# A change to a kernel

A Trainium2 kernel in raw Bass. Each change is traced through the code before it is run; then its result is given, and at the end why.

## The inputs

From the reference program:

~~~python
D_MODEL = 2048
BATCH = 1
SEQ = 256
DEPTH = 1
ATTN_WIDTH = D_MODEL // 2
CONV_WIDTH = D_MODEL - ATTN_WIDTH
D_MIX = ATTN_WIDTH + CONV_WIDTH
DIFF_HEAD_DIM = 64
N_DIFF_HEADS = ATTN_WIDTH // (2 * DIFF_HEAD_DIM)
CONV_KERNEL = 31
Q_BLOCK = 128
PEER_HEADS = 8
PEER_KEYS = 128
N_EXPERTS = PEER_KEYS * PEER_KEYS
PEER_TOPK = 16
PEER_KEY_DIM = 256
PEER_TOK_BLOCK = 64
EPS = 1e-6
IN_COLS = 3 * ATTN_WIDTH + 2 * CONV_WIDTH
kernel_name = "hybrid_diffattn_conformer_peer_block"
_drawn_inputs = setup_inputs
def setup_inputs(seed: int = 0) -> dict:
    key = jax.random.key(seed)
    ks = jax.random.split(key, 24)
    D = D_MODEL
    f32 = jnp.float32
    nrm = lambda k, shape, s: jax.random.normal(k, shape, f32) * s
    gain = lambda k, shape: 1.0 + nrm(k, shape, 0.05)
    return {
        "x": nrm(ks[0], (BATCH, SEQ, D), 1.0),
        "c": nrm(ks[1], (BATCH, D), 1.0),
        "w_ada": nrm(ks[2], (DEPTH, D, 6 * D), 0.2 * D ** -0.5),
        "b_ada": nrm(ks[3], (DEPTH, 6 * D), 0.01),
        "g_pre_mix": gain(ks[4], (DEPTH, D)),
        "g_post_mix": gain(ks[5], (DEPTH, D)),
        "g_pre_ffn": gain(ks[6], (DEPTH, D)),
        "g_post_ffn": gain(ks[7], (DEPTH, D)),
        "w_in": nrm(ks[8], (DEPTH, D, IN_COLS), D ** -0.5),
        "lambda_q1": nrm(ks[9], (DEPTH, DIFF_HEAD_DIM), 0.1),
        "lambda_k1": nrm(ks[10], (DEPTH, DIFF_HEAD_DIM), 0.1),
        "lambda_q2": nrm(ks[11], (DEPTH, DIFF_HEAD_DIM), 0.1),
        "lambda_k2": nrm(ks[12], (DEPTH, DIFF_HEAD_DIM), 0.1),
        "g_subln": gain(ks[13], (DEPTH, 2 * DIFF_HEAD_DIM)),
        "conv_w": nrm(ks[14], (DEPTH, CONV_KERNEL, CONV_WIDTH), CONV_KERNEL ** -0.5),
        "conv_b": nrm(ks[15], (DEPTH, CONV_WIDTH), 0.01),
        "conv_ln_g": gain(ks[16], (DEPTH, CONV_WIDTH)),
        "conv_ln_b": nrm(ks[17], (DEPTH, CONV_WIDTH), 0.01),
        "w_out": nrm(ks[18], (DEPTH, D_MIX, D), D_MIX ** -0.5),
        "peer_wq": nrm(ks[19], (DEPTH, D, PEER_HEADS * PEER_KEY_DIM), D ** -0.5),
        "peer_k1": nrm(ks[20], (DEPTH, PEER_KEYS, PEER_KEY_DIM // 2), (PEER_KEY_DIM // 2) ** -0.5),
        "peer_k2": nrm(ks[21], (DEPTH, PEER_KEYS, PEER_KEY_DIM // 2), (PEER_KEY_DIM // 2) ** -0.5),
        "peer_u": nrm(ks[22], (DEPTH, N_EXPERTS, D), D ** -0.5),
        "peer_v": nrm(ks[23], (DEPTH, N_EXPERTS, D), (PEER_HEADS * PEER_TOPK) ** -0.5),
    }
def setup_inputs(seed=0):
    import zlib
    import numpy as np
    out = dict(_drawn_inputs(seed))
    spreads = {}
    factors = {'g_pre_mix': 3.672,
     'g_post_mix': 4.355,
     'g_post_ffn': 8.0,
     'lambda_q1': 8.0,
     'lambda_k1': 8.0,
     'lambda_k2': 31.777,
     'g_subln': 5.113,
     'conv_b': 8.0,
     'conv_ln_g': 5.733,
     'conv_ln_b': 8.0,
     'lambda_q2': 2.778}
    for name, (base, spread) in spreads.items():
        noise = np.random.default_rng([zlib.crc32(name.encode()), seed]).standard_normal(out[name].shape)
        drawn = base * np.exp(spread * noise) if base else spread * noise
        out[name] = __import__('jax').numpy.asarray(drawn.astype(out[name].dtype))
    for name, factor in factors.items():
        out[name] = (out[name] * factor).astype(out[name].dtype)
    return out
~~~

## The kernel

This version passes the check below. Parts that the changes do not touch are left out, as marked.

~~~python
from contextlib import ExitStack
import math
import concourse.bass as bass
from concourse import mybir
P = 128
D = 2048
T = 256
KC = D // P
HEADS = 8
HEAD_DIM = 64
# ... lines 11 to 18 stand in the diff
EPS = 1e-6
LAMBDA_INIT = 0.8 - 0.6 * math.exp(-0.3 * 0)
# ... lines 21 to 23 left out
LOWEST = -3e38
RAW = 4
UNIT = 1024
UCH = UNIT // P
IN_BLOCKS = 40
# ... lines 29 to 62 stand in the diff
F32R = mybir.dt.float32r
U32 = mybir.dt.uint32
# ... lines 65 to 72 stand in the diff
        def sb(name, shape, dt=F32):
            return ctx.enter_context(nc.sbuf_tensor(name, shape, dt))
        def sem(name):
            return ctx.enter_context(nc.semaphore(name))
# ... lines 77 to 79 left out
        def region(start, *shape):
            n = int(math.prod(shape))
            v = big[:, start:start + n]
            if len(shape) == 2:
                v = v.rearrange("p (a b) -> p a b", b=shape[1])
            if len(shape) == 3:
                v = v.rearrange("p (a b c) -> p a b c", b=shape[1], c=shape[2])
            return v
        xT = region(0, KC, T)
        hT = region(4096, KC, T)
        proj = region(8192, IN_BLOCKS, T)
        convT = region(8192, CONV_CHUNKS, T)
# ... lines 92 to 98 stand in the diff
        oT = region(24832, HEADS, T)
        v_tok = region(26880, 2 * HEADS, P)
# ... lines 101 to 103 left out
        conv_wt = region(31616, CONV_CHUNKS, TAPS)
        conv_v = region(31864, 3, CONV_CHUNKS)
        lam_in = region(31888, 4, HEAD_DIM)
        stat = region(32144, 2, T)
# ... lines 108 to 114 stand in the diff
        st = region(rt, 2, KEYS)
        st2 = region(rt + 256, 2, KEYS)
        cand = region(rt + 512, TOPK, TOPK)
        cand2 = region(rt + 768, TOPK * TOPK)
        pick_a = region(rt + 1024, TOPK, TOPK)
        pick_b = region(rt + 1280, TOPK, TOPK)
        v16 = region(rt + 1536, 2, TOPK)
        top16 = region(rt + 1568, TOPK)
# ... lines 123 to 132 left out
        raw = sb("raw", [P, RAW, UNIT])
        w_hi = sb("w_hi", [P, 2, UNIT], F32R)
        w_lo = sb("w_lo", [P, 2, UNIT], F32R)
# ... lines 136 to 138 left out
        cT = sb("cT", [P, KC])
        mod_b = sb("mod_b", [P, 6 * KC])
# ... lines 141 to 152 stand in the diff
        sums = [tiny[:, 16:20], tiny[:, 20:24]]
        rcp = [tiny[:, 24:28], tiny[:, 28:32]]
        ps = ctx.enter_context(nc.psum_tensor("ps", [P, 8, 512], F32))
        x_saved = nc.dram_tensor("x_saved", (P, KC * T), F32, kind="Internal").ap()
        landed = [sem(f"landed{j}") for j in range(RAW)]
# ... lines 158 to 171 stand in the diff
        lam_dots, lam_e = sem("lam_dots"), sem("lam_e")
        conv_stat = sem("conv_stat")
        conv_sq_ready, z_ready, y_ready = sem("conv_sq_ready"), sem("z_ready"), sem("y_ready")
        o_sq_ready, o_ss, o_var = sem("o_sq_ready"), sem("o_ss"), sem("o_var")
        o_root, o_spread = sem("o_root"), sem("o_spread")
# ... lines 177 to 179 left out
        gate_in, gate_exp, sel_ready, selT_ready, selT_copied = (sem("gate_in"), sem("gate_exp"),
                                                                 sem("sel_ready"), sem("selT_ready"),
                                                                 sem("selT_copied"))
        oh_ready, oh_used = sem("oh_ready"), sem("oh_used")
        w_evac, w_early, routed = sem("w_evac"), sem("w_early"), sem("routed")
        at_hi, at_lo, ff_copied, out_ready, out_done = (sem("at_hi"), sem("at_lo"), sem("ff_copied"),
                                                        sem("out_ready"), sem("out_done"))
# ... lines 187 to 211 stand in the diff
                        src = src[bass.ds(i * (per // 2) + row, 1), :, half].rearrange("o p n -> (o p) n")
# ... lines 213 to 219 stand in the diff
                with sp.Fori(1, ph.n) as i:
                    bring(ph, i, w, block0)
            sp.wait_ge(at_lo, EXPERT_BLOCKS)
            sp.dma_start(xT.rearrange("p a b -> p (a b)"), x_saved).then_inc(x2_back, 16)
# ... lines 224 to 229 left out
        def _(gp):
# ... lines 231 to 242 left out
            gp.affine_select(out=distm[:, 0:128], in_=distm[:, 0:128], compare_op=ALU.is_ge, fill=FAR, base=0,
                             pattern=[[-1, 128]], channel_multiplier=1).then_inc(consts, 1)
            gp.affine_select(out=distm[:, 128:384], in_=distm[:, 128:384], compare_op=ALU.is_ge, fill=FAR,
                             base=128, pattern=[[-1, 256]], channel_multiplier=1).then_inc(consts, 1)
            gp.memset(head_row, 0.0).then_inc(pool, 1)
            gp.memset(head_col, 0.0).then_inc(pool, 1)
            gp.wait_ge(pool, 5)
            gp.affine_select(out=head_row, in_=head_row, compare_op=ALU.not_equal, fill=1.0, base=0,
# ... lines 251 to 279 stand in the diff
            act.dma_start(cT[:, :], c).then_inc(small_in, 16)
            act.dma_start(mod_b[:, :], b_ada).then_inc(small_in, 16)
            act.dma_start(gv[:, :, :], g_vecs).then_inc(small_in, 16)
            act.dma_start(gsub[:, :], g_subln).then_inc(small_in, 16)
            act.dma_start(conv_wt, conv_w).then_inc(small_in, 16)
# ... lines 285 to 304 left out
            def hi(ph, j, i):
                u, s = ph.u + j, ph.s + ph.nth(j)
                act.wait_ge(landed[u % RAW], at(i, ph.per // RAW * 16, (u // RAW + 1) * 16))
                if s >= 2 or i is not None:
                    act.wait_ge(split_used, at(i, ph.s_per, s - 1))
                act.activation(w_hi[:, s % 2, :], raw[:, u % RAW, :], ACT.Copy).then_inc(hi_ready, 1)
            def chunk(buf, b0, i, per):
                if i is None:
                    return buf[:, b0, :]
                return buf[:, bass.ds(i * per + b0, 1), :].rearrange("p o t -> p (o t)")
            def whole(b0, i, per):
                act.wait_ge(split_used, at(i, 2 * per, 2 * b0 + 2))
            def evac(buf, first_block):
                def put(b0, i, per):
                    whole(b0, i, per)
# ... lines 320 to 328 stand in the diff
            def run(ph, put, start=0, first=False):
                if first:
                    split_and_put(ph, None, put, True)
                    start = 1
# ... lines 333 to 342 stand in the diff
                act.wait_ge(neg_max, h + 1)
# ... lines 344 to 455 left out
        def _(pe):
            def sum_squares(counts):
                for kc in range(KC):
                    pe.wait_ge(sq_ready, counts[kc])
# ... lines 460 to 495 stand in the diff
                            pe.wait_ge(h_ready, chunks[kc])
                        for m, (w, a) in enumerate(((w_hi, a_hi), (w_hi, a_lo), (w_lo, a_hi))):
                            done = pe.matmul(ps[:, b % 2, 0:T], w[:, half, k * P:(k + 1) * P], a[:, kc, :],
                                             start=kc == 0 and m == 0, stop=kc == KC - 1 and m == 2)
                    done.then_inc(split_used, 1)
            def run(ph, chunks=None, after=None):
                if chunks:
                    for n in range(ph.s_per // 2):
                        product(ph, n, None, chunks if n == 0 else None)
                        if after:
                            after(n, None)
                with pe.Fori(1 if chunks else 0, ph.n) as i:
                    for n in range(ph.s_per // 2):
# ... lines 509 to 525 stand in the diff
                if h >= 2:
# ... lines 527 to 532 left out
                    done = pe.matmul(ps[:, bank, 128:384], q[r, 128:256], k[r, :], start=True, stop=True)
# ... lines 534 to 540 stand in the diff
                    pe.wait_ge(vt_copied, n - 1)
                for j in range(4):
# ... lines 543 to 551 stand in the diff
                    done = pe.matmul(ps[:, 7, 0:T], ones[:, :], src[:, ch, :], start=ch == 0,
                                     stop=ch == CONV_CHUNKS - 1)
                done.then_inc(ss_ready, 1)
            for h in range(HEADS):
# ... lines 556 to 569 left out
                pe.matmul(ps[:, 1, 128:256], v_tok[:, 2 * h, :], aT[:, h % 2, 128:256], start=True, stop=False)
# ... lines 571 to 583 stand in the diff
                done = pe.matmul(ps[0:HEADS, 7, 0:T], head_col[:, h, :], o_sq[:, h, :], start=h == 0,
# ... lines 585 to 592 left out
            def mix_sum(b, i):
                pe.wait_ge(sq_ready, at(i, 2, b + 2))
                src = squares[:, b, :] if i is None else \
                    squares[:, bass.ds(i * 2 + b, 1), :].rearrange("p o t -> p (o t)")
                return pe.matmul(ps[:, 7, 0:T], ones[:, :], src, start=i is None and b == 0, stop=False,
                                 skip_group_check=True)
            def behind(n, i):
                if n or i is not None:
# ... lines 601 to 607 stand in the diff
            run(PH_WQ, chunks=[KC + 9 + kc for kc in range(KC)])
            pe.wait_ge(gemm_evac, B_UP)
            pe.wait_ge(small_in, 16 * (N_SMALL + 2))
            for n in range(8):
                if n >= 2:
                    pe.wait_ge(sc_copied, n - 1)
                for j in range(4):
                    r, half = 2 * n + j // 2, j % 2
# ... lines 616 to 629 left out
            def weights(i, j):
# ... lines 631 to 636 left out
                done.then_inc(oh_used, 1)
            pe.wait_ge(selT_copied, 1)
            for j in range(4):
                weights(None, j)
# ... lines 641 to 663 stand in the diff
                            done = pe.matmul(ps[:, dt // 2, (dt % 2) * T:(dt % 2 + 1) * T],
# ... lines 665 to 676 left out
        def _(dve):
            count = [0]
            def link(ins):
                count[0] += 1
                ins.then_inc(vec, 1)
                dve.wait_ge(vec, count[0])
            def bcast_t(v, n=KC):
                return v[:, None, :].to_broadcast([P, n, T])
# ... lines 685 to 691 stand in the diff
                dve.tensor_reduce(lam_sum[:, n:n + 1], lam_in[:, 2 * n, :], AXX, ALU.add).then_inc(lam_dots, 1)
            link(dve.tensor_scalar(gsub[:, :], gsub[:, :], 1.0 - LAMBDA_INIT, None, ALU.mult))
# ... lines 694 to 716 stand in the diff
                link(dve.tensor_tensor(mod[:, a:b, :], ps[:, 6, a * KC:b * KC].rearrange("p (a b) -> p a b", b=KC),
                                       mod_b[:, a * KC:b * KC].rearrange("p (a b) -> p a b", b=KC), ALU.add))
            def scaled(group, g):
                dve.scalar_tensor_tensor(mod[:, group, :], mod[:, group, :], 1.0, gv[:, g, :], ALU.add, ALU.mult)\
                    .then_inc(mod_ready, 1)
            def modulated(scale, n_t, n_h):
# ... lines 723 to 727 left out
                for kc in range(KC):
                    dve.wait_ge(h_made, n_t + kc + 1)
                    dve.tensor_tensor(a_lo[:, kc, :], h_full[:, kc, :], a_hi[:, kc, :].bitcast(F32), ALU.subtract)\
# ... lines 731 to 775 stand in the diff
                    dve.wait_ge(aT_ready, h - 1)
# ... lines 777 to 788 left out
            def head_combine(h):
# ... lines 790 to 796 left out
                for qb, (a, b) in enumerate(((0, 128), (128, 384))):
                    done = dve.scalar_tensor_tensor(p[:, 0, a:b], p[:, 0, a:b], r[:, qb:qb + 1], p[:, 1, a:b],
                                                    ALU.mult, ALU.add)
# ... lines 800 to 808 stand in the diff
                                ps[:, 7 * (n % 2), :].rearrange("p (a b) -> p a b", a=4)).then_inc(vt_copied, 1)
            for h in range(HEADS):
# ... lines 811 to 819 stand in the diff
                    dve.tensor_tensor(convT, convT, bcast_t(stat[:, 0, :], 8), ALU.subtract).then_inc(conv_stat, 1)
            dve.wait_ge(ss_ready, 3)
# ... lines 822 to 831 left out
            for n in range(8):
                dve.wait_ge(h_hi, KC + n + 1)
                if n < 4:
                    dve.wait_ge(y_ready, n + 1)
# ... lines 836 to 845 stand in the diff
            dve.wait_ge(rs_ready, 2)
# ... lines 847 to 859 left out
            with dve.Fori(0, PH_WQ.n) as i:
                for j in range(4):
                    lo(PH_WQ, j, i)
# ... lines 863 to 900 stand in the diff
                dve.tensor_copy(ix16f, ix16[:, :, :])
# ... lines 902 to 958 left out
            def route(b0, i, per):
                dve.wait_ge(gemm_evac, at(i, per, b0 + 1))
                b = b0 - B_UP
                dst = routed_v[:, b, :] if i is None else \
                    routed_v[:, bass.ds(i * per + b, 1), :].rearrange("p o t -> p (o t)")
# ... lines 964 to 981 stand in the diff
                    if j % 2 == 0:
                        src = routed_v[:, j // 2, :] if i is None else \
                            routed_v[:, bass.ds(i * 2 + j // 2, 1), :].rearrange("p o t -> p (o t)")
                        dve.wait_ge(at_hi, at(i, 2, j // 2 + 1))
# ... lines 986 to 1008 left out
def kernel(x, c, w_ada, b_ada, g_pre_mix, g_post_mix, g_pre_ffn, g_post_ffn, w_in, lambda_q1, lambda_k1,
# ... lines 1010 to 1016 left out
    def blocks(w):
# ... lines 1018 to 1024 stand in the diff
        "c": np.ascontiguousarray(columns(c)),
# ... lines 1026 to 1048 left out
~~~

## The check

Each version is built for the chip and then run in the instruction-level simulator with its race detector on. The run must end, and the outputs must be finite and agree with the reference within bounds. A version can fail by a data race, a semaphore race, a deadlock, NaN or inf, wrong values, a read of memory that it has not written, or a refusal by the build. The simulator fills memory that was never written with NaN and refuses most reads of bytes that still belong to an earlier tile.

## Change 1, to the kernel above

~~~diff
--- before.py
+++ after.py
@@ -11,8 +11,6 @@
 TAPS = 31
 PAD = TAPS - 1
 CONV_CHUNKS = 8
-POOL_CONV_CHUNKS = 2
-LOOP_CONV_CHUNKS = 5
 PEER_HEADS = 8
 KEYS = 128
 TOPK = 16
@@ -29,34 +27,42 @@
 BLOCKS = D // P
 EXPERT_BLOCKS = KEYS
 EARLY = 2 * 2 * PEER_HEADS
+def at(i, step, first):
+    return first if i is None else i * step + first
 class Phase:
-    def __init__(self, before, n, pattern, group=None):
-        self.n, self.pattern, self.group = n, pattern, group
+    def __init__(self, before, n, pattern, group=None, row=0):
+        self.n, self.pattern, self.group, self.row = n, pattern, group, row
         self.u = before.u_end if before else 0
-        self.s = before.s_end if before else 0
-        self.a = before.a_end if before else 0
-        self.per, self.s_per, self.a_per = len(pattern), pattern.count("w"), pattern.count("a")
+        self.first = {k: before.end[k] if before else 0 for k in "wpa"}
+        self.per = len(pattern)
+        self.each = {k: pattern.count(k) for k in "wpa"}
         self.u_end = self.u + n * self.per
-        self.s_end = self.s + n * self.s_per
-        self.a_end = self.a + n * self.a_per
+        self.end = {k: self.first[k] + n * self.each[k] for k in "wpa"}
+        self.s, self.s_per, self.s_end = (x["w"] + x["p"] for x in (self.first, self.each, self.end))
         self.block = self.s // 2
     def nth(self, j):
-        return self.pattern[:j].count(self.pattern[j])
-MIXED = "wwaawwaa"
+        same = "a" if self.pattern[j] == "a" else "wp"
+        return sum(k in same for k in self.pattern[:j])
+    def halves(self, n):
+        places = [j for j, k in enumerate(self.pattern) if k != "a"]
+        return places[2 * n:2 * n + 2]
+    def done(self, j, i):
+        kind = self.pattern[j]
+        return at(i, self.each[kind], self.first[kind] + self.pattern[:j].count(kind) + 1)
 PH_SHIFT = Phase(None, KC // 2, "aaaa", 0)
 PH_SCALE = Phase(PH_SHIFT, KC // 2, "aaaa", 1)
-PH_GLU = Phase(PH_SCALE, BLOCKS // 2, MIXED, 2)
-PH_QKV = Phase(PH_GLU, (IN_BLOCKS - BLOCKS) // 2, "wwww")
-PH_ATT = Phase(PH_QKV, KC // 2, "aaaa", 3)
-PH_OUT = Phase(PH_ATT, BLOCKS // 2, MIXED, 4)
+PH_GLU = Phase(PH_SCALE, BLOCKS // 4, "ppaapwaa", 2)
+PH_CONV = Phase(PH_GLU, BLOCKS // 4, "ppaapwaa", 2, PH_GLU.n * 2)
+PH_QKV = Phase(PH_CONV, (IN_BLOCKS - BLOCKS) // 4, "ppappawpapwa", 3)
+PH_ATT = Phase(PH_QKV, (KC - 2 * PH_QKV.n) // 2, "aaaa", 3, PH_QKV.n * 2)
+PH_OUT = Phase(PH_ATT, BLOCKS // 2, "wwaawwaa", 4)
 PH_WQ = Phase(PH_OUT, BLOCKS // 2, "wwww")
-PH_EARLY = Phase(PH_WQ, EARLY // 2, "wwww")
+PH_EARLY = Phase(PH_WQ, EARLY // 2, "pppw")
 PH_GATE = Phase(PH_EARLY, KC // 2, "wwawwawwawwa", 5)
 PH_UP = Phase(PH_GATE, (EXPERT_BLOCKS - EARLY) // 2 - 2 * PH_GATE.n, "wwww")
 PH_DOWN = Phase(PH_UP, EXPERT_BLOCKS // 2, "wwww")
-PHASES = [PH_SHIFT, PH_SCALE, PH_GLU, PH_QKV, PH_ATT, PH_OUT, PH_WQ, PH_EARLY, PH_GATE, PH_UP, PH_DOWN]
-KIND = [(kind, ph.s + i * ph.s_per + ph.nth(j) if kind == "w" else ph.a + i * ph.a_per + ph.nth(j))
-        for ph in PHASES for i in range(ph.n) for j, kind in enumerate(ph.pattern)]
+PHASES = [PH_SHIFT, PH_SCALE, PH_GLU, PH_CONV, PH_QKV, PH_ATT, PH_OUT, PH_WQ, PH_EARLY, PH_GATE, PH_UP, PH_DOWN]
+UNITS = [(ph, i, j) for ph in PHASES for i in range(ph.n) for j in range(ph.per)]
 B_UP = PH_EARLY.block
 B_END = B_UP + EXPERT_BLOCKS
 F32 = mybir.dt.float32
@@ -65,8 +71,6 @@
 ALU = mybir.AluOpType
 ACT = mybir.ActivationFunctionType
 AXX = mybir.AxisListType.X
-def at(i, step, first):
-    return first if i is None else i * step + first
 def build_block(nc, x, c, w_ada, b_ada, g_vecs, w_in, lambdas, g_subln, conv_w, conv_vecs,
                 w_out, peer_wq, peer_keys, peer_u, peer_v, out):
     with ExitStack() as ctx:
@@ -92,7 +96,8 @@
         conv_sq = region(10240, CONV_CHUNKS, T)
         mixT = region(8192, KC, T)
         squares = region(12288, KC, T)
-        acc = region(18432, D)
+        acc_even = region(18432, D)
+        acc_odd = region(6144, D)
         head_row = region(20480, HEADS, P)
         head_col = region(21504, HEADS, HEADS)
         upad = region(22528, CONV_CHUNKS, T + PAD)
@@ -108,7 +113,7 @@
         keysT = region(16384, 2, KEYS)
         rs = region(16640, T)
         o_sq = region(4096, HEADS, T)
-        o_rs = region(6144, T)
+        o_rs = region(31888, T)
         s_all = region(12288, 16, 2 * KEYS)
         rt = 22528
         h_full = squares
@@ -141,12 +146,13 @@
         mod = sb("mod", [P, 6, KC])
         gv = sb("gv", [P, 4, KC])
         gsub = sb("gsub", [P, 1])
-        sel_T = sb("sel_T", [P, 3, T])
-        oh2 = sb("oh2", [P, 2, 4, P])
+        scratch = sb("scratch", [P, 9 * T])
+        oh2 = scratch[:, 0:4 * T].rearrange("p (s a b) -> p s a b", s=2, a=4)
+        oh1b = scratch[:, 4 * T:6 * T].rearrange("p (a b) -> p a b", b=P)
+        sel_T = scratch[:, 6 * T:9 * T].rearrange("p (a b) -> p a b", b=T)
+        acc_last = scratch[:, 0:D]
         gel = sb("gel", [P, 2, T])
-        oh1b = sb("oh1b", [P, 4, P])
-        oh1 = (gel[:, :, :].rearrange("p a b -> p (a b)").rearrange("p (a b) -> p a b", b=P), oh1b[:, :, :])
-        pool_tmp = gel[:, 0, :]
+        oh1 = (gel[:, :, :].rearrange("p a b -> p (a b)").rearrange("p (a b) -> p a b", b=P), oh1b)
         tiny = sb("tiny", [P, 32])
         lam_sum, lam_exp, neg_lam = tiny[:, 0:2], tiny[:, 2:4], tiny[:, 4:5]
         mx = [tiny[:, 8:12], tiny[:, 12:16]]
@@ -158,14 +164,16 @@
         x_in, small_in = sem("x_in"), sem("small_in")
         hi_ready, lo_ready, split_used, ada_used = (sem("hi_ready"), sem("lo_ready"), sem("split_used"),
                                                     sem("ada_used"))
+        lo_pool = sem("lo_pool")
+        unit_done = {"w": lo_ready, "p": lo_pool, "a": ada_used}
         gemm_evac = sem("gemm_evac")
         consts, pool = sem("consts"), sem("pool")
-        vec, acc_clear, s_first = sem("vec"), sem("acc_clear"), sem("s_first")
+        vec, s_first = sem("vec"), sem("s_first")
         sq_ready, ss_ready, var_ready, rs_ready = (sem("sq_ready"), sem("ss_ready"), sem("var_ready"),
                                                    sem("rs_ready"))
         silu_c, mod_sum, mod_ready = sem("silu_c"), sem("mod_sum"), sem("mod_ready")
         t_ready, h_hi, h_made, h_ready = sem("t_ready"), sem("h_hi"), sem("h_made"), sem("h_ready")
-        gate_sig, glu_ready, pool_conv, tap = sem("gate_sig"), sem("glu_ready"), sem("pool_conv"), sem("tap")
+        glu_ready, tap = sem("glu_ready"), sem("tap")
         s_ready, s_read, neg_max, exp_done = sem("s_ready"), sem("s_read"), sem("neg_max"), sem("exp_done")
         a_ready, aT_ready, aT_copied = sem("a_ready"), sem("aT_ready"), sem("aT_copied")
         o_ready, o_copied, vt_ready, vt_copied = sem("o_ready"), sem("o_copied"), sem("vt_ready"), sem("vt_copied")
@@ -187,25 +195,36 @@
         ada = w_ada.rearrange("(k p) n -> k p n", p=P)
         N_SMALL = 7
         block = ctx.enter_context(nc.Block())
+        def low_part(engine, ph, j, i):
+            u, s = ph.u + j, ph.s + ph.nth(j)
+            engine.wait_ge(hi_ready, at(i, ph.s_per, s + 1))
+            engine.tensor_tensor(w_lo[:, s % 2, :], raw[:, u % RAW, :], w_hi[:, s % 2, :].bitcast(F32),
+                                 ALU.subtract).then_inc(unit_done[ph.pattern[j]], 1)
         @block.sync
         def _(sp):
             def slot_free(ph, j, i):
                 u = ph.u + j
                 if u < RAW and i is None:
                     return
-                kind, n = KIND[u - RAW + (0 if i is None else ph.per)]
-                per = ph.s_per if kind == "w" else ph.a_per
-                done = lo_ready if kind == "w" else ada_used
-                sp.wait_ge(done, n + 1 if i is None else i * per + (n + 1 - per))
+                if i is None:
+                    before, it, place = UNITS[u - RAW]
+                    count = before.done(place, it)
+                elif j >= RAW:
+                    before, place, count = ph, j - RAW, ph.done(j - RAW, i)
+                else:
+                    before, place = ph, j - RAW + ph.per
+                    count = at(i, ph.each[ph.pattern[place]],
+                               ph.done(place, None) - ph.each[ph.pattern[place]])
+                sp.wait_ge(unit_done[before.pattern[place]], count)
             def bring(ph, i, w, block0=0):
                 for j, kind in enumerate(ph.pattern):
                     nth = ph.nth(j)
                     slot_free(ph, j, i)
-                    per, src = (ph.s_per, w) if kind == "w" else (ph.a_per, ada)
+                    per, src = (ph.each["a"], ada) if kind == "a" else (ph.s_per, w)
                     half = slice((nth % 2) * UNIT, (nth % 2 + 1) * UNIT)
                     if kind == "a":
                         half = slice(ph.group * D + half.start, ph.group * D + half.stop)
-                    row = nth // 2 + (block0 if kind == "w" else 0)
+                    row = nth // 2 + (ph.row if kind == "a" else block0)
                     if i is None:
                         src = src[row, :, half]
                     else:
@@ -213,7 +232,7 @@
                     u = ph.u + j
                     sp.dma_start(raw[:, u % RAW, :], src).then_inc(landed[u % RAW], 16)
             for ph, w, block0 in ((PH_SHIFT, None, 0), (PH_SCALE, None, 0), (PH_GLU, w_in, 0),
-                                  (PH_QKV, w_in, BLOCKS), (PH_ATT, None, 0), (PH_OUT, w_out, 0),
+                                  (PH_CONV, w_in, PH_CONV.block), (PH_QKV, w_in, BLOCKS), (PH_ATT, None, 0), (PH_OUT, w_out, 0),
                                   (PH_WQ, peer_wq, 0), (PH_EARLY, peer_u, 0), (PH_GATE, peer_u, EARLY),
                                   (PH_UP, peer_u, EARLY + 4 * PH_GATE.n), (PH_DOWN, peer_v, 0)):
                 bring(ph, None, w, block0)
@@ -251,29 +270,12 @@
                              pattern=[[-1, HEADS], [0, P]], channel_multiplier=1).then_inc(consts, 1)
             gp.affine_select(out=head_col, in_=head_col, compare_op=ALU.not_equal, fill=1.0, base=0,
                              pattern=[[1, HEADS], [-1, HEADS]], channel_multiplier=0).then_inc(consts, 1)
-            gp.memset(upad[:, :, 0:PAD], 0.0).then_inc(pool, 1)
-            gp.wait_ge(pool, 6)
-            gp.wait_ge(gate_sig, 1)
-            gp.tensor_tensor(upad[:, :, PAD:PAD + T], proj[:, 0:8, :], proj[:, 8:16, :], ALU.mult)\
-                .then_inc(glu_ready, 1)
-            gp.wait_ge(glu_ready, 1)
-            gp.wait_ge(small_in, 16 * N_SMALL)
-            n = 6
-            for ch in range(CONV_CHUNKS - POOL_CONV_CHUNKS, CONV_CHUNKS):
-                gp.tensor_scalar(convT[:, ch, :], upad[:, ch, 0:T], conv_wt[:, ch, 0:1], conv_v[:, 0, ch:ch + 1],
-                                 ALU.mult, ALU.add).then_inc(pool, 1)
-                n += 1
-                for j in range(1, TAPS):
-                    gp.wait_ge(pool, n)
-                    gp.tensor_scalar(pool_tmp, upad[:, ch, j:j + T], conv_wt[:, ch, j:j + 1], None, ALU.mult)\
-                        .then_inc(pool, 1)
-                    n += 1
-                    gp.wait_ge(pool, n)
-                    done = gp.tensor_tensor(convT[:, ch, :], convT[:, ch, :], pool_tmp, ALU.add)
-                    done.then_inc(pool, 1)
-                    n += 1
-            gp.wait_ge(pool, n)
-            gp.memset(pool_tmp, 0.0).then_inc(pool_conv, 1)
+            gp.memset(upad[:, :, 0:PAD], 0.0).then_inc(consts, 1)
+            for ph in (PH_GLU, PH_CONV, PH_QKV, PH_EARLY):
+                with gp.Fori(0, ph.n) as i:
+                    for j, kind in enumerate(ph.pattern):
+                        if kind == "p":
+                            low_part(gp, ph, j, i)
         @block.scalar
         def _(act):
             act.dma_start(xT.rearrange("p a b -> p (a b)"), x).then_inc(x_in, 16)
@@ -320,9 +322,9 @@
                     act.activation(chunk(buf, b0 - first_block, i, per), ps[:, b0 % 2, 0:T], ACT.Copy)\
                         .then_inc(gemm_evac, 1)
                 return put
-            def split_and_put(ph, i, put, first=False):
-                for j, kind in enumerate(ph.pattern):
-                    if kind == "w":
+            def split_and_put(ph, i, put, first=False, skip=0):
+                for j, kind in enumerate(ph.pattern[skip:], skip):
+                    if kind != "a":
                         hi(ph, j, i)
                         if ph.nth(j) % 2 and not (first and ph.nth(j) == 1):
                             put(ph.block + ph.nth(j) // 2 - 1, i, ph.s_per // 2)
@@ -333,10 +335,18 @@
                 with act.Fori(start, ph.n) as i:
                     split_and_put(ph, i, put)
             to_proj = evac(proj, 0)
-            run(PH_GLU, to_proj, first=True)
-            split_and_put(PH_QKV, None, to_proj)
-            act.wait_ge(gemm_evac, BLOCKS)
-            act.activation(proj[:, 8:16, :], proj[:, 8:16, :], ACT.Sigmoid).then_inc(gate_sig, 1)
+            def to_glu(b0, i, per):
+                if b0 % 2 == 0:
+                    to_proj(b0, i, per)
+                    return
+                whole(b0, i, per)
+                act.activation(chunk(proj, b0, i, per), ps[:, b0 % 2, 0:T], ACT.Sigmoid).then_inc(gemm_evac, 1)
+            run(PH_GLU, to_glu, first=True)
+            run(PH_CONV, to_glu)
+            hi(PH_QKV, 0, None)
+            hi(PH_QKV, 1, None)
+            to_glu(BLOCKS - 1, None, 1)
+            split_and_put(PH_QKV, None, to_proj, skip=2)
             run(PH_QKV, to_proj, start=1)
             to_proj(IN_BLOCKS - 1, None, 1)
             def exps(h):
@@ -460,36 +470,18 @@
                     done = pe.matmul(ps[:, 7, 0:T], ones[:, :], squares[:, kc, :], start=kc == 0, stop=kc == KC - 1)
                 done.then_inc(ss_ready, 1)
             def modulation(group):
+                acc = (acc_even, acc_odd, acc_even, acc_odd, acc_even, acc_last)[group]
                 for dc in range(KC):
                     done = pe.matmul(ps[:, 6, group * KC + dc:group * KC + dc + 1], acc[:, dc * P:(dc + 1) * P],
                                      ones[:, 0:1], start=True, stop=True)
                 done.then_inc(mod_sum, 1)
-            def ada(ph, j, i):
-                u, n = ph.u + j, ph.a + ph.nth(j)
-                pe.wait_ge(landed[u % RAW], at(i, ph.per // RAW * 16, (u // RAW + 1) * 16))
-                kc = ph.nth(j) // 2 if i is None else i * (ph.a_per // 2) + ph.nth(j) // 2
-                col = cT[:, kc:kc + 1] if i is None else cT[:, bass.ds(kc, 1)]
-                for k in range(UCH):
-                    dc = ph.group * KC + (n % 2) * UCH + k
-                    done = pe.matmul(ps[:, 6, dc:dc + 1], raw[:, u % RAW, k * P:(k + 1) * P], col,
-                                     start=i is None and ph.nth(j) == 0 and k == 0, stop=False,
-                                     skip_group_check=True)
-                done.then_inc(ada_used, 1)
-            def ada_head(it, j):
-                u, n = PH_ATT.u + 4 * it + j, PH_ATT.a + 4 * it + j
-                pe.wait_ge(landed[u % RAW], (u // RAW + 1) * 16)
-                kc = 2 * it + j // 2
-                for k in range(UCH):
-                    dc = PH_ATT.group * KC + (n % 2) * UCH + k
-                    done = pe.matmul(ps[:, 6, dc:dc + 1], raw[:, u % RAW, k * P:(k + 1) * P], cT[:, kc:kc + 1],
-                                     start=False, stop=False, skip_group_check=True)
-                done.then_inc(ada_used, 1)
             def product(ph, n, i, chunks=None):
                 b = ph.block + n
                 if b >= 2 or i is not None:
                     pe.wait_ge(gemm_evac, at(i, ph.s_per // 2, b - 1))
                 for half in range(2):
-                    pe.wait_ge(lo_ready, at(i, ph.s_per, ph.s + 2 * n + half + 1))
+                    place = ph.halves(n)[half]
+                    pe.wait_ge(unit_done[ph.pattern[place]], ph.done(place, i))
                     for k in range(UCH):
                         kc = half * UCH + k
                         if chunks is not None:
@@ -509,17 +501,14 @@
                         product(ph, n, i)
                         if after:
                             after(n, i)
-            pe.wait_ge(consts, 7)
-            pe.wait_ge(silu_c, 1)
-            for ph in (PH_SHIFT, PH_SCALE):
-                for j in range(4):
-                    ada(ph, j, None)
-                if ph is PH_SHIFT:
-                    sum_squares([1] * KC)
-                with pe.Fori(1, ph.n) as i:
-                    for j in range(4):
-                        ada(ph, j, i)
+            pe.wait_ge(consts, 8)
+            sum_squares([1] * KC)
+            pe.wait_ge(ada_used, PH_SHIFT.end["a"])
+            modulation(0)
+            pe.wait_ge(ada_used, PH_SCALE.end["a"])
+            modulation(1)
             run(PH_GLU, chunks=[kc + 1 for kc in range(KC)])
+            run(PH_CONV)
             run(PH_QKV)
             pe.wait_ge(gemm_evac, IN_BLOCKS)
             def scores(h):
@@ -534,7 +523,7 @@
                 done.then_inc(s_ready, 1)
             scores(0)
             scores(1)
-            pe.wait_ge(ada_used, PH_GLU.a_end)
+            pe.wait_ge(ada_used, PH_CONV.end["a"])
             modulation(2)
             for n in range(4):
                 if n >= 2:
@@ -543,9 +532,6 @@
                     done = pe.transpose(ps[:, 7 * (n % 2), j * P:(j + 1) * P],
                                         proj[:, 32 + 2 * n + j // 2, (j % 2) * P:(j % 2 + 1) * P], ident[:, :])
                 done.then_inc(vt_ready, 1)
-            pe.wait_ge(mod_ready, 2)
-            for j in range(4):
-                ada(PH_ATT, j, None)
             def over_channels(src, ready):
                 pe.wait_ge(*ready)
                 for ch in range(CONV_CHUNKS):
@@ -571,13 +557,13 @@
                 pe.matmul(ps[:, 1, 128:256], v_tok[:, 2 * h + 1, :], aT[:, h % 2, 256:384], start=False,
                           stop=True).then_inc(o_ready, 1)
                 if h == 5:
-                    pe.wait_ge(tap, TAPS * (CONV_CHUNKS - POOL_CONV_CHUNKS))
-                    over_channels(convT, (pool_conv, 1))
+                    over_channels(convT, (tap, TAPS * CONV_CHUNKS))
                 if h == 7:
                     over_channels(conv_sq, (conv_sq_ready, 1))
-                if h < HEADS - 1:
-                    for j in range(4):
-                        ada_head(h + 1, j)
+                if h == 6:
+                    pe.wait_ge(mod_ready, 2)
+                    pe.wait_ge(ada_used, PH_ATT.end["a"])
+                    modulation(3)
             pe.wait_ge(conv_var, 1)
             for h in range(HEADS):
                 pe.wait_ge(o_sq_ready, h + 1)
@@ -601,7 +587,7 @@
                     mix_sum(n - 1, i)
             y_chunks = [KC + kc // 2 + 1 for kc in range(KC)]
             run(PH_OUT, chunks=y_chunks, after=behind)
-            pe.wait_ge(ada_used, PH_OUT.a_end)
+            pe.wait_ge(ada_used, PH_OUT.end["a"])
             modulation(4)
             mix_sum(BLOCKS - 1, None).then_inc(ss_ready, 1)
             sum_squares([KC + 2 + kc // 4 for kc in range(KC)])
@@ -641,23 +627,16 @@
             with pe.Fori(1, T // 16) as i:
                 for j in range(4):
                     weights(i, j)
-            for i0 in (None, 1):
-                def gate_body(i):
-                    for n in range(PH_GATE.s_per // 2):
-                        product(PH_GATE, n, i)
-                        ada(PH_GATE, 3 * n + 2, i)
-                if i0 is None:
-                    gate_body(None)
-                else:
-                    with pe.Fori(1, PH_GATE.n) as i:
-                        gate_body(i)
+            run(PH_GATE)
+            pe.wait_ge(ada_used, PH_GATE.end["a"])
+            modulation(5)
             run(PH_UP)
             def down(i):
                 for j in range(4):
                     blk = j // 2
                     if j % 2 == 0:
                         pe.wait_ge(at_lo, at(i, 2, blk + 1))
-                    pe.wait_ge(lo_ready, at(i, 4, PH_DOWN.s + j + 1))
+                    pe.wait_ge(lo_ready, PH_DOWN.done(j, i))
                     for k in range(UCH):
                         dt = (j % 2) * UCH + k
                         for n, (w, a) in enumerate(((w_hi, a_hi), (w_hi, a_lo), (w_lo, a_hi))):
@@ -685,7 +664,6 @@
             def inverse_variance(bank, n, dst, done):
                 link(dve.tensor_scalar(dst, bank, 1.0 / n, EPS, ALU.mult, ALU.add))
                 dve.reciprocal(dst, dst).then_inc(done, 1)
-            link(dve.memset(acc, 0.0))
             dve.wait_ge(small_in, 16 * N_SMALL)
             for n in range(2):
                 link(dve.tensor_tensor(lam_in[:, 2 * n, :], lam_in[:, 2 * n, :], lam_in[:, 2 * n + 1, :], ALU.mult))
@@ -694,23 +672,26 @@
             dve.wait_ge(lam_e, 1)
             link(dve.tensor_tensor(neg_lam, lam_exp[:, 1:2], lam_exp[:, 0:1], ALU.subtract))
             link(dve.tensor_scalar(neg_lam, neg_lam, -LAMBDA_INIT, None, ALU.add))
-            dve.wait_ge(ss_ready, 1)
-            inverse_variance(ps[:, 7, 0:T], D, rs, var_ready)
-            def ada_step(ph, j, i):
-                u, n = ph.u + j, ph.a + ph.nth(j)
+            dve.wait_ge(silu_c, 1)
+            def ada_step(ph, j, i, acc):
+                u, nth = ph.u + j, ph.nth(j)
                 dve.wait_ge(landed[u % RAW], at(i, ph.per // RAW * 16, (u // RAW + 1) * 16))
-                dve.wait_ge(ada_used, at(i, ph.a_per, n - 1))
-                dst = acc[:, (n % 2) * UNIT:(n % 2 + 1) * UNIT]
-                kc = ph.nth(j) // 2 if i is None else i * (ph.a_per // 2) + ph.nth(j) // 2
-                col = cT[:, kc:kc + 1] if i is None else cT[:, bass.ds(kc, 1)]
-                dve.scalar_tensor_tensor(dst, raw[:, u % RAW, :], col, dst, ALU.mult, ALU.add)\
+                dst = acc[:, (nth % 2) * UNIT:(nth % 2 + 1) * UNIT]
+                if i is None and ph.row == 0 and nth < 2:
+                    dve.tensor_scalar(dst, raw[:, u % RAW, :], cT[:, 0:1], None, ALU.mult).then_inc(ada_used, 1)
+                    return
+                dve.wait_ge(ada_used, at(i, ph.each["a"], ph.first["a"] + nth - 1))
+                kc = at(i, ph.each["a"] // 2, ph.row + nth // 2)
+                dve.scalar_tensor_tensor(dst, raw[:, u % RAW, :], cT[:, bass.ds(kc, 1)], dst, ALU.mult, ALU.add)\
                     .then_inc(ada_used, 1)
-            def lo(ph, j, i, per=1):
-                u, s = ph.u + j % ph.per, ph.s + ph.nth(j % ph.per)
-                shift = j // ph.per * ph.s_per
-                dve.wait_ge(hi_ready, at(i, per * ph.s_per, s + 1 + shift))
-                dve.tensor_tensor(w_lo[:, s % 2, :], raw[:, u % RAW, :], w_hi[:, s % 2, :].bitcast(F32),
-                                  ALU.subtract).then_inc(lo_ready, 1)
+            def sums_of(ph, acc):
+                for j in range(4):
+                    ada_step(ph, j, None, acc)
+                with dve.Fori(1, ph.n) as i:
+                    for j in range(4):
+                        ada_step(ph, j, i, acc)
+            def lo(ph, j, i):
+                low_part(dve, ph, j, i)
             def mod_add(a, b, *ready):
                 if ready:
                     dve.wait_ge(*ready)
@@ -731,45 +712,74 @@
                         .then_inc(h_ready, 1)
                     if kc + 3 < KC:
                         t(kc + 3)
-            mod_add(0, 2, ada_used, PH_SCALE.a_end)
+            sums_of(PH_SHIFT, acc_even)
+            dve.wait_ge(ss_ready, 1)
+            inverse_variance(ps[:, 7, 0:T], D, rs, var_ready)
+            sums_of(PH_SCALE, acc_odd)
+            mod_add(0, 2, mod_sum, 2)
             scaled(1, 0)
             dve.wait_ge(mod_ready, 1)
             dve.wait_ge(rs_ready, 1)
             modulated(1, 0, 0)
-            def mixed(ph):
-                def body(i):
-                    for j, kind in enumerate(ph.pattern):
-                        (lo if kind == "w" else ada_step)(ph, j, i)
-                body(None)
-                with dve.Fori(1, ph.n) as i:
-                    body(i)
-            mixed(PH_GLU)
+            def mixed(ph, i, acc):
+                for j, kind in enumerate(ph.pattern):
+                    if kind == "w":
+                        lo(ph, j, i)
+                    if kind == "a":
+                        ada_step(ph, j, i, acc)
+            def glu(first, i):
+                dve.wait_ge(gemm_evac, at(i, 2, 2 * first + 2))
+                pair = [proj[:, bass.ds(at(i, 2, 2 * first + k), 1), :].rearrange("p o t -> p (o t)")
+                        for k in range(2)]
+                dst = upad[:, bass.ds(at(i, 1, first), 1), PAD:PAD + T].rearrange("p o t -> p (o t)")
+                dve.tensor_tensor(dst, pair[0], pair[1], ALU.mult).then_inc(glu_ready, 1)
             def conv_tap(ch, j, ntap):
-                if j == 0:
+                if isinstance(j, int) and j == 0:
                     dve.tensor_scalar(chan(convT, ch), chan(upad, ch)[:, 0:T], wcol(ch, 0), bcol(ch), ALU.mult,
                                       ALU.add).then_inc(tap, 1)
                     return
                 dve.wait_ge(tap, ntap)
-                dve.scalar_tensor_tensor(chan(convT, ch), chan(upad, ch)[:, j:j + T], wcol(ch, j), chan(convT, ch),
-                                         ALU.mult, ALU.add).then_inc(tap, 1)
+                dve.scalar_tensor_tensor(chan(convT, ch), chan(upad, ch)[:, bass.ds(j, T)], wcol(ch, j),
+                                         chan(convT, ch), ALU.mult, ALU.add).then_inc(tap, 1)
             def chan(buf, ch):
                 if isinstance(ch, int):
                     return buf[:, ch, :]
                 return buf[:, bass.ds(ch, 1), :].rearrange("p o t -> p (o t)")
             def wcol(ch, j):
                 if isinstance(ch, int):
-                    return conv_wt[:, ch, j:j + 1]
+                    return conv_wt[:, ch, bass.ds(j, 1)]
                 return conv_wt[:, bass.ds(ch, 1), j:j + 1].rearrange("p o t -> p (o t)")
             def bcol(ch):
                 return conv_v[:, 0, ch:ch + 1] if isinstance(ch, int) else conv_v[:, 0, bass.ds(ch, 1)]
-            for j in range(8):
-                lo(PH_QKV, j, None)
+            mixed(PH_GLU, None, acc_even)
+            with dve.Fori(1, PH_GLU.n) as i:
+                mixed(PH_GLU, i, acc_even)
+                glu(-1, i)
+            mixed(PH_CONV, None, acc_even)
+            glu(PH_GLU.n - 1, None)
             dve.wait_ge(glu_ready, 1)
-            with dve.Fori(0, LOOP_CONV_CHUNKS) as i:
-                for j in range(8):
-                    lo(PH_QKV, 8 + j, i, per=2)
-                    for k in range(4 * j, min(4 * j + 4, TAPS)):
-                        conv_tap(i, k, i * TAPS + k)
+            conv_tap(0, 0, 0)
+            with dve.Fori(1, PH_CONV.n) as i:
+                mixed(PH_CONV, i, acc_even)
+                glu(PH_GLU.n - 1, i)
+                for k in range(10):
+                    conv_tap(0, i * 10 + (k - 9), i * 10 + (k - 9))
+            def qkv(i):
+                ch, taps = at(i, 1, 1), 0
+                for j, kind in enumerate(PH_QKV.pattern):
+                    if kind == "w":
+                        lo(PH_QKV, j, i)
+                    if kind == "a":
+                        ada_step(PH_QKV, j, i, acc_odd)
+                    until = TAPS * (j + 1) // PH_QKV.per
+                    for k in range(taps, until):
+                        conv_tap(ch, k, at(i, TAPS, TAPS + k))
+                    taps = until
+            qkv(None)
+            glu(CONV_CHUNKS - 1, None)
+            dve.wait_ge(glu_ready, CONV_CHUNKS)
+            with dve.Fori(1, PH_QKV.n) as i:
+                qkv(i)
             def head_scores(h):
                 dve.wait_ge(s_ready, h + 1)
                 if h >= 2:
@@ -800,9 +810,8 @@
                 done.then_inc(a_ready, 1)
             head_scores(0)
             head_scores(1)
-            mod_add(2, 3, mod_sum, 1)
+            mod_add(2, 3, mod_sum, 3)
             dve.tensor_tensor(mod[:, 2, :], mod[:, 2, :], gv[:, 1, :], ALU.mult).then_inc(mod_ready, 1)
-            dve.memset(acc, 0.0).then_inc(acc_clear, 1)
             for n in range(4):
                 dve.wait_ge(vt_ready, n + 1)
                 dve.tensor_copy(v_tok[:, 4 * n:4 * n + 4, :],
@@ -811,9 +820,11 @@
                 head_combine(h)
                 if h + 2 < HEADS:
                     head_scores(h + 2)
-                for ch in range(LOOP_CONV_CHUNKS, CONV_CHUNKS - POOL_CONV_CHUNKS):
-                    for j in range(8 * h, min(8 * h + 8, TAPS)):
-                        conv_tap(ch, j, TAPS * ch + j)
+                for j in range(8 * h, min(8 * h + 8, TAPS)):
+                    conv_tap(CONV_CHUNKS - 1, j, TAPS * (CONV_CHUNKS - 1) + j)
+                if h < 4:
+                    for j in (2 * h, 2 * h + 1):
+                        ada_step(PH_ATT, j % 4, j // 4, acc_odd)
                 if h == 5:
                     dve.wait_ge(ss_ready, 2)
                     link(dve.tensor_scalar(stat[:, 0, :], ps[:, 7, 0:T], 1.0 / (P * CONV_CHUNKS), None, ALU.mult))
@@ -836,10 +847,10 @@
                 src = oT[:, 2 * n:2 * n + 2, :] if n < 4 else convT[:, 2 * n - 8:2 * n - 6, :]
                 dve.tensor_tensor(a_lo[:, 2 * n:2 * n + 2, :], src, a_hi[:, 2 * n:2 * n + 2, :].bitcast(F32),
                                   ALU.subtract).then_inc(h_ready, 1)
-            dve.wait_ge(acc_clear, 1)
-            dve.wait_ge(ada_used, PH_ATT.a_end)
-            mixed(PH_OUT)
-            mod_add(3, 5, mod_sum, 2)
+            mixed(PH_OUT, None, acc_even)
+            with dve.Fori(1, PH_OUT.n) as i:
+                mixed(PH_OUT, i, acc_even)
+            mod_add(3, 5, mod_sum, 5)
             scaled(4, 2)
             dve.wait_ge(ss_ready, 4)
             inverse_variance(ps[:, 7, 0:T], D, rs, var_ready)
@@ -863,38 +874,34 @@
             base = count[0]
             with dve.Fori(0, 2 * PEER_HEADS) as r:
                 step = [0]
-                def chain(ins, before_max=None):
+                def chain(ins, before_max=False):
                     step[0] += 1
                     ins.then_inc(vec, 1)
                     dve.wait_ge(vec, r * CHAIN_STEPS + (base + step[0]))
-                    if before_max is not None:
-                        if before_max >= 0:
-                            lo(PH_EARLY, before_max, r)
-                        else:
-                            dve.memset(tiny[:, 7:8], 0.0)
-                lo(PH_EARLY, 0, r)
+                    if before_max:
+                        dve.memset(tiny[:, 7:8], 0.0)
                 dve.wait_ge(sc_copied, 8)
                 chain(dve.tensor_copy(st.rearrange("p a b -> p (a b)"),
-                                      s_all[:, bass.ds(r, 1), :].rearrange("p o n -> p (o n)")), -1)
+                                      s_all[:, bass.ds(r, 1), :].rearrange("p o n -> p (o n)")), True)
                 for half in range(2):
                     d = dve.max(v16[:, half, 0:8], st[:, half, :])
-                chain(d, -1)
+                chain(d, True)
                 for half in range(2):
                     dve.max_index(ix16[:, half, 0:8], v16[:, half, 0:8], st[:, half, :])
                     d = dve.match_replace(st2[:, half, :], v16[:, half, 0:8], st[:, half, :], LOWEST)
-                chain(d, 1)
+                chain(d, True)
                 for half in range(2):
                     d = dve.max(v16[:, half, 8:16], st2[:, half, :])
-                chain(d, -1)
+                chain(d, True)
                 for half in range(2):
                     dve.max_index(ix16[:, half, 8:16], v16[:, half, 8:16], st2[:, half, :])
                 chain(dve.tensor_tensor(cand, v16[:, 0, :].unsqueeze(2).to_broadcast([P, TOPK, TOPK]),
-                                        v16[:, 1, None, :].to_broadcast([P, TOPK, TOPK]), ALU.add), -1)
+                                        v16[:, 1, None, :].to_broadcast([P, TOPK, TOPK]), ALU.add), True)
                 flat = cand.rearrange("p a b -> p (a b)")
-                chain(dve.max(top16[:, 0:8], flat), 2)
+                chain(dve.max(top16[:, 0:8], flat), True)
                 dve.max_index(pos16[:, 0, 0:8], top16[:, 0:8], flat)
-                chain(dve.match_replace(cand2, top16[:, 0:8], flat, LOWEST), -1)
-                chain(dve.max(top16[:, 8:16], cand2), -1)
+                chain(dve.match_replace(cand2, top16[:, 0:8], flat, LOWEST), True)
+                chain(dve.max(top16[:, 8:16], cand2), True)
                 chain(dve.max_index(pos16[:, 0, 8:16], top16[:, 8:16], cand2))
                 lo(PH_EARLY, 3, r)
                 dve.tensor_scalar(pos16[:, 1, :], pos16[:, 0, :], 4, None, ALU.logical_shift_right)
@@ -964,18 +971,20 @@
                 dve.tensor_tensor(dst, dst, gel[:, b0 % 2, :], ALU.mult).then_inc(routed, 1)
             def up_body(ph, i, first=False):
                 for j, kind in enumerate(ph.pattern):
+                    if kind == "a":
+                        ada_step(ph, j, i, acc_last)
                     if kind == "w":
                         lo(ph, j, i)
                         if ph.nth(j) % 2 and not (first and ph.nth(j) == 1):
                             route(ph.block + ph.nth(j) // 2 - 1, i, ph.s_per // 2)
+            dve.wait_ge(oh_used, T // 4)
             up_body(PH_GATE, None, True)
             with dve.Fori(1, PH_GATE.n) as i:
                 up_body(PH_GATE, i)
-            dve.wait_ge(ada_used, PH_GATE.a_end)
-            mod_add(5, 6)
-            dve.tensor_tensor(mod[:, 5, :], mod[:, 5, :], gv[:, 3, :], ALU.mult).then_inc(mod_ready, 1)
             with dve.Fori(0, PH_UP.n) as i:
                 up_body(PH_UP, i)
+            mod_add(5, 6, mod_sum, 6)
+            dve.tensor_tensor(mod[:, 5, :], mod[:, 5, :], gv[:, 3, :], ALU.mult).then_inc(mod_ready, 1)
             route(B_END - 1, None, 1)
             def down(i):
                 for j in range(4):
@@ -1018,7 +1027,8 @@
         w = np.asarray(w)
         return np.ascontiguousarray(w.reshape(KC, P, -1, P).transpose(2, 1, 0, 3)).reshape(-1, P, D)
     w_in_b = blocks(w_in[0])
-    w_in_b = np.concatenate([w_in_b[24:40], w_in_b[0:24]])
+    pairs = np.stack([w_in_b[24:32], w_in_b[32:40]], axis=1).reshape(BLOCKS, P, D)
+    w_in_b = np.concatenate([pairs, w_in_b[0:24]])
     u = np.asarray(peer_u[0]).reshape(KEYS, KEYS, KC, P).transpose(0, 3, 2, 1)
     arrays = {
         "x": np.ascontiguousarray(np.asarray(x)[0].T.reshape(KC, P, T).transpose(1, 0, 2)).reshape(P, KC * T),
~~~

### Trace

1. The hunks in order.
   - Constants: the two conv-chunk constants go and `at` moves up.
   - `Phase`: counts are kept per kind "w", "p", "a", with `row`, `halves` and `done` added. PH_CONV is new, and QKV carries ada units.
   - Regions: `acc` becomes `acc_even` (18432), `acc_odd` (6144) and `acc_last`. `o_rs` moves to 31888.
   - `scratch` holds oh2, oh1b and sel_T. Semaphore `lo_pool` is new; gate_sig, pool_conv and acc_clear go.
   - Sync queue: `slot_free` and `bring` follow the kinds.
   - GpSimd: conv is removed and the low parts of "p" units are added. The upad memset counts on `consts`.
   - ScalarE: the sigmoid moves into evacuation.
   - TensorE: ada matmuls go and `modulation` serves all six groups.
   - VectorE: ada sums, per-block GLU, all conv taps, fewer `lo` calls.
   - Host: GLU blocks are interleaved.

2. Phase arithmetic. SHIFT and SCALE hold 32 a each. GLU has n=4 with 3 p, 1 w, 4 a: 8 blocks, 16 a. CONV is the same with row 8, so kc runs 8..15. QKV has n=6 with 6 p, 2 w, 4 a: 24 blocks, kc 0..11. ATT has n=(16-12)/2=2 and row 12, so kc is 12..15. Every `per` is 4, 8 or 12, so `u % RAW` is fixed per place. Each group gets all 16 rows.

3. Does `slot_free` name the right predecessor? For i None, `UNITS[u - RAW]` gives phase, trip and place, and `done` adds `it*each`. In a loop with j<4 the place is j-4+per and the count is `i*each + done - each`, the previous trip. QKV j=2, i=1: place 10, kind w, first w = 4+4 = 8, cnt 1, done 10, count 2+8 = 10. The None trip's second w is the tenth lo_ready. It closes.

4. Can two engines clash on w_lo? `low_part` waits `hi_ready` at s+1, and `hi` for s waits `split_used` >= s-1, which TensorE posts after using s-2. So whichever engine wrote s-2, its bytes are consumed. `product` waits `unit_done[ph.pattern[place]]` at `ph.done(place, i)`. lo_pool has only GpSimd as incrementer, lo_ready only VectorE. GpSimd's operands are all SBUF, which it may access.

5. ScalarE blocks. In GLU trip i, nth=1 puts block 2i-1: b0=-1, -1%2=1, hence Sigmoid, bank 1. nth=3 puts block 2i, Copy. CONV with i=0 puts b0=7, and the last trip puts up to 14. Then hi(QKV,0), hi(QKV,1) and `to_glu(BLOCKS - 1, None, 1)` handle 15. `skip=2` resumes at place 2; place 4 (nth 3) puts 16. QKV i=1, nth 1: 4+15=19. No block is skipped or doubled. The host stack places value 24+k at block 2k and gate 32+k at 2k+1, matching the parity.

6. GLU on VectorE. Loop i=1..3 calls `glu(-1, i)`: waits gemm_evac 2i, reads proj 2i-2 and 2i-1, writes upad i-1. Then glu(3), glu(4..6) with wait 2i+8, glu(7) with wait 16. Can this deadlock? Block 2i-1 is put after the first two `hi` of trip i; those need only slots freed by trip i-1. Block 15 is put before hi of QKV place 3, and VectorE reaches glu(7) after its QKV trip 0. No cycle.

7. Does convT overwrite unread proj? convT[ch] is proj[ch]. convT[0] starts after glu_ready 1; glu(0) consumed proj 0 and 1. convT[1] starts in `qkv(None)`, and convT[7] overlaps proj[7], consumed by glu(3). glu(7) reads 14 and 15, outside convT. For upad[1] in `qkv(None)`, glu(1) has no wait of its own beyond `glu_ready` 1, but taps issued later on VectorE have been waited on. The Trainium skill calls VectorE strict FIFO and warns that a read directly after a write needs a semaphore or an intervening op; here many ops and satisfied `tap` waits stand between. For ch>=2 `dve.wait_ge(glu_ready, CONV_CHUNKS)` orders it outright.

8. Tap counts. Channel 0: one, then i*10+(k-9) gives 1..10, 11..20, 21..30, total 31. `qkv(None)`: ch 1, waits 31+k. Trip i: ch i+1, waits 31i+31+k; trip 5, k=30 waits 216, and 31*6+30=216. Channel 7 runs in heads 0..3 from 217 to 248. TensorE waits 248 at h=5, and VectorE finishes after head 3. `31*(j+1)//12` reaches 31 at j=11.

9. Pad columns: who zeroes upad[:, :, 0:30] before the taps? GpSimd posts the eighth `consts`, TensorE waits `consts, 8`, then products, evacuation and VectorE's gemm_evac wait follow. `pool` still reaches the 5 that GpSimd waits for; the removed waits on 6 and up went with their block. Other waits on `consts` may stand in omitted lines and cannot be judged.

10. Accumulators. `i is None and ph.row == 0 and nth < 2` overwrites, so no clear is needed; ATT and CONV have nonzero rows and continue. Later steps wait ada_used first+nth-1, which covers index n-2, the last writer of that half. acc_even: group 2 starts after mod_sum 2, group 4 after mod_sum 3. acc_odd: group 1 is read before `mod_add(0, 2, mod_sum, 2)`, and only then can `modulated` begin.

11. acc_odd lies in hT chunks 8..15. Is hT live when group 3 starts? VectorE waited `h_made` for all 16 chunks; the statement that reads hT is omitted. Could attention buffers sit there? The bytes from v_tok's end, 28928, to conv_wt at 31616 are 2688 elements, enough for two p pairs (1536), aT (768) and distm (384), though those lines are omitted. o_sq ends at 6144, and the former overlap with o_rs is removed: 31888..32144 is exactly lam_in, used only at the start. stat begins at 32144.

12. acc_last covers scratch 0..2048 of 2304: oh2 1024, oh1b 512, sel_T 768. `dve.wait_ge(oh_used, T // 4)` is 64, and TensorE posts 4+15*4=64. All one-hots are read by then, and sel_T's reads precede those. Size is unchanged.

13. Bank 6. Six modulations give mod_sum 1..6; the waits are 2, 3, 5, 6. Modulation 3 waits `mod_ready, 2`, after VectorE read group 2. Modulation 5 follows the WQ products, which depend on mod_add(3,5). `down` writes bank 6 only after at_lo, which VectorE posts after mod_add(5,6), itself linked. start=True per column clears only bits, and each column is one complete matmul, so earlier data survives.

14. Remaining loops. ATT steps run in heads 0..3 with i=0 or 1; kc is 12..15. TensorE needs them at h=6, reachable. PH_EARLY "pppw": GpSimd handles three over 16 trips, `lo(PH_EARLY, 3, r)` handles the fourth over 16 trips. The chained steps keep their number, so CHAIN_STEPS still fits. `silu_c` is now waited on by VectorE before it uses cT.

15. Weighing. No fault was found in the printed lines. The riskiest new access is acc_odd over hT, closed for group 1 by `mod_add(0, 2, mod_sum, 2)` and for group 3 by `dve.wait_ge(h_made, n_t + kc + 1)`. The residual risk is in omitted lines: an alias in 6144..8192 or a partial wait on `consts`. The forecast is a pass.

Verdict before the run: it passes the check (chance of passing: 80 in 100).

### Result

The version passed the check.

## Why change 1 passed

A near version deadlocked:

~~~text
DeadlockException: Deadlock detected!
simulate(): machine quiescent with 43 timeline(s) still parked — deadlock:
  core 0 I-2123: parked on SemWait { wait: SyncWait { sync_type: semaphore, id: 108, ant_name: Some("split_used"), wait_mode: sem_ge_imm, wait_value: Some(401), wait_reg: None }, receive_overhead_ns: 8 }
  core 0 I-4287: parked on SemWait { wait: SyncWait { sync_type: semaphore, id: 107, ant_name: Some("lo_ready"), wait_mode: sem_ge_imm, wait_value: Some(401), wait_reg: None }, receive_overhead_ns: 29 }
~~~

From that version to this one:

~~~diff
--- before.py
+++ after.py
@@ -637,5 +637,5 @@
                     if j % 2 == 0:
                         pe.wait_ge(at_lo, at(i, 2, blk + 1))
-                    pe.wait_ge(lo_ready, at(i, 4, PH_DOWN.s + j + 1))
+                    pe.wait_ge(lo_ready, PH_DOWN.done(j, i))
                     for k in range(UCH):
                         dt = (j % 2) * UCH + k
~~~

The riskiest point was the meaning of `s` once weight units were split between two engines. `self.s` adds kinds "w" and "p", but `lo_ready` is raised only for "w"; "p" units raise `lo_pool`. Any wait that pairs `lo_ready` with `ph.s` then asks for too much.

Recounted, `PH_DOWN.s` = 16 + 16 + 48 + 32 + 32 + 64 + 64 + 128 = 400. The "p" units number 12 + 12 + 36 + 48 = 108, so `PH_DOWN.first["w"]` is 292. This version waits `PH_DOWN.done(j, i)`, which is 293 for the first unit.

The near version kept `at(i, 4, PH_DOWN.s + j + 1)`, which is 401, the value in the message for `lo_ready`. With `split_used` at 400, ScalarE can issue `hi` for s = 400 and 401, and VectorE can bring `lo_ready` to 294 at most. The `hi` for s = 402 waits `split_used` 401, the other parked wait. TensorE would supply it only after 401 on `lo_ready`, so the cycle closes. The message names no engines; TensorE and ScalarE are the likely owners.

Before the change every weight unit was a "w" raising `lo_ready`, so both counts agreed. The rule comes from the code, and the message confirms it.

The trace in hindsight. The forecast was right. Steps 3 and 4 checked the per-kind counts in `slot_free` and `product`, but the separate wait in `down`, where the near version failed, was never counted. Step 14, headed "Remaining loops", skips it.

Step 11 is false in "the former overlap with o_rs is removed" as said of o_sq: o_sq ends at 6144 and the old o_rs began there, so those two never overlapped. The move avoids acc_odd, which starts at 6144.

Step 11 also guessed the layout of omitted buffers between 28928 and 31616, and step 9 left omitted `consts` waits open. The pass shows that neither causes a fault in the simulator; it does not confirm the guessed layout, and no run on a chip is shown.

To carry over. When a change splits the increments of one semaphore between two by engine, recompute every wait on the old semaphore from the new per-kind count, including hand-written waits outside the shared helper.
